# A change to a kernel

A Trainium2 kernel in raw Bass. Each change is traced through the code before it is run; then its result is given, and at the end why.

## The inputs

From the reference program:

~~~python
D_MODEL = 1024
BATCH = 1
SEQ = 512
DEPTH = 1
CHUNK = 64
N_META = 16
N_PAD = CHUNK - N_META
EPS = 1e-6
SSD_EXPAND = 2
SSD_D_INNER = SSD_EXPAND * D_MODEL
SSD_HEAD_DIM = 64
SSD_N_HEADS = SSD_D_INNER // SSD_HEAD_DIM
SSD_N_GROUPS = 8
SSD_HEADS_PER_GROUP = SSD_N_HEADS // SSD_N_GROUPS
SSD_D_STATE = 128
SSD_CONV_W = 4
SSD_CONV_DIM = SSD_D_INNER + 2 * SSD_N_GROUPS * SSD_D_STATE
SC_WIDTH = D_MODEL
SC_CONV_W = 3
N_BRANCH = 2
PEER_HEADS = 8
PEER_N_KEYS = 128
PEER_N_EXPERTS = PEER_N_KEYS * PEER_N_KEYS
PEER_D_KEY = 256
PEER_HALF = PEER_D_KEY // 2
PEER_TOPK = 16
PEER_BLOCK = CHUNK
PROJ_SIZES = (
    SSD_D_INNER,
    SSD_D_INNER,
    SSD_N_GROUPS * SSD_D_STATE,
    SSD_N_GROUPS * SSD_D_STATE,
    SSD_N_HEADS,
    SC_WIDTH,
    SC_WIDTH,
    SC_WIDTH,
    N_BRANCH * D_MODEL,
)
PROJ_TOTAL = sum(PROJ_SIZES)
N_HEADS_A = 8
N_KV_A = 2
HEAD_DIM_A = 64
WINDOW = 128
BLOCK = 128
N_HEADS_B = 8
QK_NOPE = 64
QK_ROPE = 32
V_DIM_B = 64
Q_LORA = 256
def setup_inputs(seed=0):
    out = dict(first_inputs(seed))
    for name, value in second_inputs(seed + 1).items():
        if name != "x":
            out[name + "_2"] = value
    return out
def setup_inputs(seed=0):
    import zlib
    import numpy as np
    out = dict(_drawn_inputs(seed))
    spreads = {}
    factors = {'ssd_conv_b': 3.0,
     'ssd_d': 3.41,
     'q_a_norm_2': 8.0,
     'kv_a_norm_2': 5.047,
     'post_norm_mix_2': 10.119,
     'pre_norm_mlp_2': 36.752,
     'post_norm_mlp_2': 52.94,
     'sinks_2': 7.207}
    for name, (base, spread) in spreads.items():
        noise = np.random.default_rng([zlib.crc32(name.encode()), seed]).standard_normal(out[name].shape)
        drawn = base * np.exp(spread * noise) if base else spread * noise
        out[name] = __import__('jax').numpy.asarray(drawn.astype(out[name].dtype))
    for name, factor in factors.items():
        out[name] = (out[name] * factor).astype(out[name].dtype)
    return out
~~~

## The kernel

This version passes the check below. Parts that the changes do not touch are left out, as marked.

~~~python
from contextlib import ExitStack
import concourse.bass as bass
import numpy as np
from concourse import mybir
F32 = mybir.dt.float32
BF16 = mybir.dt.bfloat16
I32 = mybir.dt.int32
U32 = mybir.dt.uint32
ALU = mybir.AluOpType
ACT = mybir.ActivationFunctionType
AX = mybir.AxisListType.X
ds = bass.ds
# ... lines 13 to 15 left out
S = 512
NT = S // P
TT = 2
TOK = TT * P
META = 16
L = META + S
# ... lines 22 to 29 stand in the diff
HPG = HEADS // GROUPS
GW = HPG * HDIM
CONV_TAPS, SC_TAPS = 4, 3
# ... lines 33 to 40 left out
PH, NKEY, TOPK = 8, 128, 16
SLOTS = PH * TOPK
class Chain:
    def __init__(self, eng, sem):
        self.eng, self.sem, self.base, self.n = eng, sem, 0, 0
# ... lines 46 to 52 left out
        self.wait()
    def enter(self, i, per):
        self.saved, self.per, self.base, self.n = self.base + self.n, per, i * per + (self.base + self.n), 0
# ... lines 56 to 66 stand in the diff
        made[0] += 1
        return f"{name}_{made[0]}"
    def sem(name, keep=False):
        s = nc.alloc_semaphore(unique(name))
        if not keep:
            in_phase.append(s)
        return s
# ... lines 74 to 80 left out
    def sbuf(ctx, name, shape, dt=F32):
        return ctx.enter_context(nc.sbuf_tensor(unique(name), shape, dt))
    def psum(ctx, name, shape, dt=F32):
# ... lines 84 to 89 stand in the diff
    ones = sbuf(top, "ones", [P, P])
    hidden = sbuf(top, "hidden", [P, P], BF16)
    eps = sbuf(top, "eps", [P, 1])
    const_init, const_ready = sem("const_init"), sem("const_ready")
    with nc.Block() as block:
# ... lines 95 to 113 left out
    def norm_turn(tag, src, gain_dram, dst, off, load=None, meta=None, row_gain_dram=None, keep=None, turn=True,
                  bg=None):
        n_tiles = src.shape[1]
        with ExitStack() as ctx:
# ... lines 118 to 121 left out
            normed = keep if keep is not None else sbuf(ctx, tag + "normed", [P, n_tiles, D])
# ... lines 123 to 131 left out
            meta_loaded, gain_loaded = sem(tag + "meta_loaded"), sem(tag + "gain_loaded", keep=True)
# ... lines 133 to 138 left out
            with nc.Block() as block:
                @block.sync
                def _(sp):
                    if load is not None:
                        for i in range(n_tiles):
                            sp.dma_start(src[:, i, :], load[i * P:(i + 1) * P, :]).then_inc(loaded[i], 16)
                    if row_gain is not None:
                        sp.dma_start(row_gain[:], row_gain_dram.partition_broadcast(P).rearrange(
                            "p a d -> p (a d)")).then_inc(row_gain_in, 16)
                    if meta is not None:
                        sp.dma_start(meta[:, :], t["meta_tokens"]).then_inc(meta_loaded, 16)
                @block.gpsimd
                def _(pool):
                    if gain is not None:
                        pool.dma_start(gain[:], gain_columns(gain_dram, KD),
                                       allow_slow_non_contiguous=True).then_inc(gain_loaded, 16)
                    if bg:
                        bg.gather(pool)
# ... lines 157 to 178 left out
                def _(dve):
                    chain = Chain(dve, step)
                    for n, (x, y, i, rows) in enumerate(parts):
# ... lines 182 to 188 stand in the diff
                                                     ALU.mult).then_inc(scaled, 1)
                        else:
                            dve.tensor_scalar(y, x, scale[0:rows, i:i + 1], None, ALU.mult).then_inc(scaled, 1)
# ... lines 192 to 239 left out
    h = sbuf(top, "h", [P, NT, D])
    part_h = [h[:, i * TT:(i + 1) * TT, :] for i in range(2)]
    u1 = sbuf(top, "u", [P, TT, D])
    chosen1, weight1 = sbuf(top, "chosen", [P, TT, SLOTS], I32), sbuf(top, "weight", [P, TT, SLOTS])
    first = ExitStack()
    with first:
        uT = sbuf(first, "uT", [P, KD, L])
        with ExitStack() as ctx:
            x_in = sbuf(ctx, "x_in", [P, NT, D])
# ... lines 249 to 254 stand in the diff
            xs = sbuf(mixed, "xs", [P, NT, INNER])
            xs_meta = sbuf(mixed, "xs_meta", [META, INNER])
            bt = sbuf(mixed, "bt", [P, NT, GROUPS * STATE])
            bt_meta = sbuf(mixed, "bt_meta", [META, GROUPS * STATE])
            bf = sbuf(mixed, "bf", [P, GROUPS, L])
            cf = sbuf(mixed, "cf", [P, GROUPS, L])
# ... lines 261 to 269 stand in the diff
        z0, z1 = z[:, 0:TT, :], z[:, TT:NT, :]
        wide = lambda x: x.rearrange("p m (a b) -> p (m a) b", b=TOK)
        def tail_of_one(half, yT, gates, slab, xT, bg, plan):
            if bg:
                bg.plan(plan[0])
            merge(nc, t, sem, sbuf, psum, ident, uT, z[:, half * TT:(half + 1) * TT, :], yT, gates, part_h[half], half, bg)
# ... lines 276 to 278 left out
            norm_turn("ffn_", part_h[half], None, xT, 0, row_gain_dram=t["ln_ffn"], keep=u[half], bg=bg)
# ... lines 280 to 282 left out
            route(nc, t, sem, sbuf, psum, slab_loader, ident, xT, slab, chosen[half], weight[half], bg)
            end_phase()
        with ExitStack() as ctx:
            yT = sbuf(ctx, "yT", [P, INNER // P, TOK])
# ... lines 287 to 296 stand in the diff
    def block_two(half, seen, bg, plans):
        x = part_h[half]
# ... lines 299 to 303 left out
        norm_turn("final_", x, None, None, 0, row_gain_dram=t["ln_final"].rearrange("(a d) -> a d", a=1), keep=x,
# ... lines 305 to 348 left out
    with ExitStack() as ctx:
        seen = []
        bg_ctx = ExitStack()
        with bg_ctx:
# ... lines 353 to 358 stand in the diff
            scratch_too):
    w_in = t["w_in"][0]
    with ExitStack() as ctx:
        slab = [sbuf(ctx, f"in_slab{i}", [P, KD, SLAB]) for i in range(2)]
        wdt = sbuf(ctx, "wdt", [P, KD, HEADS])
        taps = sbuf(ctx, "conv_taps", [P, 32, CONV_TAPS])
# ... lines 365 to 374 left out
        small, dt_landed = sem("conv_small_landed", keep=True), sem("wdt_landed", keep=True)
# ... lines 376 to 386 left out
        with nc.Block() as block:
            @block.sync
            def _(sp):
                slab_loader(sp, [s[:] for s in slab], landed, product, NT,
                            [(lambda s: w3[:, :, ds(s * SLAB + O_XS, SLAB)], 8),
                             (lambda s: w3[:, :, ds(s * SLAB + O_Z, SLAB)], 4)])
            @block.gpsimd
            def _(pool):
                pool.dma_start(taps[:], t["ssd_conv_w"][0].rearrange("(j p) k -> p j k", p=P),
                               allow_slow_non_contiguous=True).then_inc(small, 16)
                pool.dma_start(bias[:], t["ssd_conv_b"].rearrange("a (j p) -> p (a j)", p=P),
                               allow_slow_non_contiguous=True).then_inc(small, 16)
                pool.dma_start(wdt[:], w3[:, :, O_DT:O_DT + HEADS]).then_inc(dt_landed, 16)
                for b in pre:
                    pool.memset(b[:, 0:CONV_TAPS - 1], 0.0).then_inc(cleared, 1)
            @block.tensor
            def _(pe):
                def product_tile(i, j):
# ... lines 405 to 409 left out
                    for h in range(2):
                        for k in range(KD):
                            ins = pe.matmul(pair[j % 2][:, h, 0:HALF], slab[s][:, k, c:c + P],
                                            uT[:, k, h * HALF:(h + 1) * HALF], start=k == 0, stop=k == KD - 1)
# ... lines 414 to 429 left out
                for j in range(8):
                    product_tile(2, j)
                    if j:
                        turn_tile(2, j - 1, bf[:, j - 1, :])
                product_tile(3, 0)
                turn_tile(2, 7, bf[:, 7, :])
# ... lines 436 to 439 left out
                for m in range(NT + 1):
                    rows = P if m < NT else META
                    at = META + m * P if m < NT else 0
                    for k in range(KD):
                        ins = pe.matmul(dt_bank[0:rows, m, :], uT[:, k, at:at + rows], wdt[:, k, :],
# ... lines 445 to 447 left out
                for i in range(2):
                    for s in range(2):
                        pe.wait_ge(landed[s], 64 + (i + 1) * 16)
                        for m in range(NT):
# ... lines 452 to 454 left out
                            for k in range(KD):
                                ins = pe.matmul(pair[m // 2][:, m % 2, :], uT[:, k, META + m * P:META + (m + 1) * P],
# ... lines 457 to 459 left out
            def _(act):
# ... lines 461 to 468 left out
                def act_tile(i, j, dst, turned_before=True):
# ... lines 470 to 472 left out
                    act.activation(dst, acc[j % 2][:], ACT.Silu, bias=bias[:, ds(i * 8 + j, 1)]).then_inc(act_done, 1)
# ... lines 474 to 481 left out
                tiles(2, lambda j: bf[:, j, :], False)
                tiles(3, lambda j: cf[:, j, :], False)
                for i in range(2):
                    for s in range(2):
                        for m in range(NT):
                            act.wait_ge(product, 32 + (i * 2 + s) * NT + (m + 1))
                            act.activation(z[:, m, ds(i * 2 * SLAB + s * SLAB, SLAB)], pair[m // 2][:, m % 2, :],
                                           ACT.Silu).then_inc(z_used, 1)
            @block.vector
            def _(dve):
                chain = Chain(dve, conv_step)
                dve.wait_ge(small, 32)
                def conv_tile(i, j):
# ... lines 495 to 499 left out
                    chain.link(dve.tensor_scalar(a[:], b[:, 0:L], taps[:, ds(w, 1), 0], None, ALU.mult))
                    for k in range(1, CONV_TAPS):
                        ins = dve.scalar_tensor_tensor(a[:], b[:, k:k + L], taps[:, ds(w, 1), k], a[:],
                                                       ALU.mult, ALU.add)
# ... lines 504 to 518 left out
                for i in range(2):
                    tiles(i, lambda j: xs[:, :, ds((i * 8 + j) * P, P)], lambda j: xs_meta[:, ds((i * 8 + j) * P, P)])
                tiles(2, lambda j: bt[:, :, j * P:(j + 1) * P], lambda j: bt_meta[:, j * P:(j + 1) * P])
# ... lines 522 to 526 left out
def scan(nc, t, sem, sbuf, psum, consts, z, xs, xs_meta, bt, bt_meta, bf, cf, dt, scratch):
# ... lines 528 to 530 left out
    RING = 4
    with ExitStack() as ctx:
# ... lines 533 to 579 left out
        with nc.Block() as block:
            @block.sync
            def _(sp):
                for i, name in enumerate(("ssd_dt_bias", "ssd_a_log", "ssd_d")):
                    sp.dma_start(rows[:, i, :], t[name][0:1, :].partition_broadcast(P)[:, 0, :]).then_inc(rows_in, 16)
            @block.gpsimd
            def _(pool):
# ... lines 587 to 597 left out
                with pool.Fori(0, NT) as c:
                    chain.enter(c, GROUPS)
                    for g in range(GROUPS):
# ... lines 601 to 609 left out
                        pool.tensor_copy(b_now[:, g % RING, :], bf[:, g, ds(c * P + META, P)])
                        pool.tensor_copy(c_now[:, g % RING, :], cf[:, g, ds(c * P + META, P)])
                        pool.tensor_copy(bt_now[:, g % RING, :], chunk(bt[:, :, g * STATE:(g + 1) * STATE], c))
# ... lines 613 to 622 left out
            def _(act):
# ... lines 624 to 640 left out
                def square_group(c, g):
                    act.wait_ge(y_ready, c * GROUPS + (GROUPS + g + 1))
                    act.wait_ge(squared, c * GROUPS + (g + 1))
                    act.activation(square[:], chunk(z[:, :, g * GW:(g + 1) * GW], c), ACT.Square,
                                   accum_out=ssq[:, ds(c * GROUPS + g, 1)]).then_inc(squared, 1)
# ... lines 646 to 659 left out
            def _(dve):
# ... lines 661 to 664 left out
                for n, (d, x, a) in enumerate(each(dt, soft[0], soft[1])):
                    chain.link(dve.tensor_tensor(x, d, bias[n], ALU.add))
                    dve.scalar_tensor_tensor(a, x, -1.0, x, ALU.mult, ALU.max).then_inc(abs_ready, 1)
                for n, (w, e) in enumerate(each(soft[1], soft[2])):
                    dve.wait_ge(exp_ready, n + 1)
                    dve.tensor_scalar(w, e, 1.0, None, ALU.add).then_inc(one_ready, 1)
                for n, (x, w, e, l) in enumerate(each(soft[0], soft[1], soft[2], soft[3])):
# ... lines 672 to 675 left out
                    chain.link(dve.tensor_tensor(x, x, e, ALU.add))
# ... lines 677 to 679 left out
                    dve.tensor_tensor(x, x, l, ALU.add).then_inc(dt_ready, 1)
# ... lines 681 to 691 left out
                for n, (a, w, m, l) in enumerate(each(v[:, :, 0, :], v[:, :, 1, :], nacum, left)):
                    chain.link(dve.tensor_scalar(m, a, -1.0, None, ALU.mult))
                    dve.tensor_tensor(l, m, w, ALU.add).then_inc(left_ready, 1)
# ... lines 695 to 699 left out
                def finish_group(c, g):
# ... lines 701 to 705 left out
                    ychain.link(dve.tensor_tensor(y[:], y[:], yo[g % 2][:, 0, :], ALU.add))
                    ychain.link(dve.tensor_tensor(y[:], y[:], xskip[:, g % RING, :], ALU.add))
                    o = chunk(z[:, :, w], c)
                    dve.tensor_tensor(o, o, y[:], ALU.mult).then_inc(y_ready, 1)
                with dve.Fori(0, NT) as c:
                    ychain.enter(c, 4 * GROUPS)
                    for g in range(GROUPS):
# ... lines 713 to 721 left out
                        dve.tensor_tensor(state[:, w], state[:, w], grown[g % 2][:, 0:GW],
                                          ALU.add).then_inc(state_done, 1)
# ... lines 724 to 781 left out
class Experts:
    RING, PART = 16, 8
    def __init__(self, nc, t, sem, ctx, sbuf, u, h, chosen, weight):
        self.u, self.h, self.weight = u, h, weight
        self.picks = chosen[:].rearrange("p m n -> p (m n)")
# ... lines 787 to 789 left out
        self.dots = sbuf(ctx, "dots", [P, TT, SLOTS])
        self.gelu = sbuf(ctx, "dots_gelu", [P, TT, SLOTS])
        self.coef = sbuf(ctx, "coef", [P, TT, SLOTS])
# ... lines 793 to 798 stand in the diff
        self.goal = min(self.goal + n, self.all)
    def gather(self, pool, most=None):
        if self.sent == 0:
            pool.sem_inc(self.rows_used, self.RING)
# ... lines 803 to 805 left out
        while self.sent < end:
            table = self.sent // (TT * SLOTS)
            stop = min(end, (table + 1) * TT * SLOTS)
            first, at = self.sent, self.sent % (TT * SLOTS)
            with pool.Fori(0, (stop - first) // self.RING) as i:
                for part in range(self.RING // self.PART):
                    n = i * self.RING + (first + part * self.PART)
                    pool.wait_ge(self.rows_used, n + self.PART)
                    pool.tensor_copy(self.index[part][:], self.picks[:, ds(i * self.RING + (at + part * self.PART), self.PART)]
# ... lines 815 to 824 left out
    def activate(self, act):
        while self.active < TT and (self.active + 1) * SLOTS <= self.goal:
            m = self.active
            act.wait_ge(self.rows_used, self.RING + (m + 1) * SLOTS)
            act.activation(self.gelu[:, m, :], self.dots[:, m, :], ACT.Gelu).then_inc(self.gelu_ready, 1)
            self.active += 1
    def use(self, dve, n):
        end = min(self.done + n, self.goal)
        while self.done < end:
            section = self.done // SLOTS
            dot, m = section < TT, section % TT
            stop = min(end, (section + 1) * SLOTS)
            if not dot and self.done % SLOTS == 0:
                dve.wait_ge(self.gelu_ready, m + 1)
# ... lines 839 to 855 stand in the diff
        if dot:
# ... lines 857 to 865 stand in the diff
    w_in = t["w_in"][0].rearrange("(k p) n -> p k n", p=P)
    KI = INNER // P
# ... lines 868 to 871 left out
    with ExitStack() as ctx:
        slab = [sbuf(ctx, f"mix_slab{i}", [P, KD, SLAB]) for i in range(2)]
        gain = sbuf(ctx, "ssd_gain", [P, KI])
        taps = sbuf(ctx, "sc_taps", [P, KD, SC_TAPS])
# ... lines 876 to 882 left out
        gain_in, taps_in, x_in = (sem(x, keep=True) for x in ("ssd_gain_in", "sc_taps_in", "x_again_in"))
# ... lines 884 to 905 left out
        with nc.Block() as block:
            @block.sync
            def _(sp):
                for n, src in enumerate(sources):
                    if n >= 2:
                        sp.wait_ge(product, 2 * (n - 1))
                    dst = wide(n % 2) if SSD <= n < SHORT else slab[n % 2][:]
                    sp.dma_start(dst, src).then_inc(landed[n % 2], 16)
            @block.gpsimd
            def _(pool):
                pool.dma_start(gain[:], t["ssd_norm"].rearrange("a (j p) -> p (a j)", p=P),
                               allow_slow_non_contiguous=True).then_inc(gain_in, 16)
                pool.dma_start(taps[:], t["sc_conv_w"][0].rearrange("(j p) k -> p j k", p=P),
                               allow_slow_non_contiguous=True).then_inc(taps_in, 16)
                pool.dma_start(h, t["x"][0, half * TOK:(half + 1) * TOK, :].rearrange("(m p) d -> p m d", p=P)
                               ).then_inc(x_in, 16)
                if bg:
                    bg.gather(pool)
            @block.tensor
            def _(pe):
# ... lines 926 to 932 left out
                with pe.Fori(0, 2) as i:
                    for s in range(2):
                        pe.wait_ge(landed[s], i * 16 + 16)
                        for q in range(2):
                            pe.wait_ge(gates_used, i * 4 + (2 * s + q + 1))
                            for j in range(2):
                                c = (2 * q + j) * P
                                for k in range(KD):
                                    ins = pe.matmul(turned[2 * s + q][:, j, :], slab[s][:, k, c:c + P], uT[:, k, own],
# ... lines 942 to 953 left out
                for n in range(CONV, SSD):
                    pe.wait_ge(landed[n % 2], 16 * (n // 2 + 1))
                    for q in range(2):
                        conv = (n - CONV) % 3 < 2
                        tiles(r, lambda j, k: slab[n % 2][:, k, (2 * q + j) * P:(2 * q + j + 1) * P],
                              lambda k: uT[:, k, before_c if conv else own], KD, W if conv else TOK)
# ... lines 960 to 982 left out
            def _(act):
# ... lines 984 to 989 left out
                with act.Fori(0, 2) as i:
                    for p_ in range(4):
                        act.wait_ge(product, i * 4 + (p_ + 1))
                        act.activation(gates[:, ds(i * 8 + 2 * p_, 2), :], turned[p_][:], ACT.Sigmoid
# ... lines 994 to 1003 left out
            def _(dve):
                chain = Chain(dve, step)
                if bg:
                    bg.use(dve, BG_MERGE[0])
                dve.wait_ge(taps_in, 16)
                for s in range(2):
                    for q in range(2):
# ... lines 1011 to 1015 left out
                        for j in (2 * q, 2 * q + 1):
                            w = 4 * s + j
                            chain.mark(dve.tensor_scalar(vT[:, w, :], prod[:, j, 0:TOK], taps[:, w, 0:1], None, ALU.mult))
                        chain.wait()
                        for k in range(1, SC_TAPS):
                            for j in (2 * q, 2 * q + 1):
                                w = 4 * s + j
                                chain.mark(dve.scalar_tensor_tensor(vT[:, w, :], prod[:, j, k:k + TOK],
                                                                    taps[:, w, k:k + 1], vT[:, w, :], ALU.mult, ALU.add))
                            chain.wait()
                        if bg:
                            bg.use(dve, BG_MERGE[1])
                    for q in range(2):
# ... lines 1029 to 1031 left out
                        if bg:
                            bg.use(dve, BG_MERGE[2])
                dve.wait_ge(gates_used, 12)
                for n in range(SSD, SHORT):
# ... lines 1036 to 1039 left out
                    if bg:
                        bg.use(dve, BG_MERGE[3])
                for n in range(SHORT, OUT):
                    for q in range(2):
# ... lines 1044 to 1049 left out
                        dve.tensor_tensor(o, o, gated[:], ALU.add).then_inc(dve_used, 1)
                        if bg:
                            bg.use(dve, BG_MERGE[4])
                dve.wait_ge(x_in, 16)
                for n in range(OUT, OUT + 2):
                    for m in range(TT):
# ... lines 1056 to 1064 stand in the diff
    with ExitStack() as ctx:
        keys = sbuf(ctx, "keys", [P, Q, P])
        keysT = sbuf(ctx, "keysT", [P, Q, P])
# ... lines 1068 to 1078 left out
        pairs_rest = sbuf(ctx, "pairs_rest", [P, PH, TOPK * TOPK])
        top_ = sbuf(ctx, "pairs_top", [P, PH, TOPK])
        pos = sbuf(ctx, "pairs_pos", [P, PH, TOPK], U32)
        half_pos = sbuf(ctx, "half_pos", [P, 2, SLOTS], U32)
        half_posf = sbuf(ctx, "half_posf", [P, 2, SLOTS])
        count = sbuf(ctx, "count16", [P, TOPK])
        key_no = sbuf(ctx, "key_no", [P, 2, SLOTS])
        expsum = sbuf(ctx, "route_expsum", [P, PH])
        keys_in, counted = sem("keys_in", keep=True), sem("counted")
# ... lines 1088 to 1092 left out
        with nc.Block() as block:
            @block.sync
            def _(sp):
                slab_loader(sp, slab, landed, scores_done, 4,
                            [(lambda s: w_q[:, :, ds(s * SLAB, SLAB)], 4)])
            @block.gpsimd
            def _(pool):
                pool.dma_start(keys[:], t["peer_sub_keys"][0].rearrange("h j k d -> k (h j) d")).then_inc(keys_in, 16)
                pool.iota(count[:], [[1, TOPK]], base=0, channel_multiplier=0,
                          allow_small_or_imprecise_dtypes=True).then_inc(counted, 1)
                if bg:
                    bg.gather(pool)
            @block.tensor
            def _(pe):
# ... lines 1107 to 1114 left out
                def score_tile(i, j):
                    pe.wait_ge(q_used, i * 8 + (j + 1 + 2))
                    pe.wait_ge(scores_used, i * 8 + (j + 1))
                    for m in range(TT):
                        ins = pe.matmul(scores[j % 2][:, m, :], qT[j % 2][:, m * P:(m + 1) * P],
                                        keysT[:, ds(i * 8 + j, 1), :].rearrange("p a k -> p (a k)"),
                                        start=True, stop=True)
                    ins.then_inc(scores_done, 1)
                with pe.Fori(0, 2) as i:
                    for j in range(8):
# ... lines 1125 to 1128 left out
                        for k in range(KD):
                            ins = pe.matmul(product[j % 2][:, 0:TOK], slab[j // 4][:, k, c:c + P], uT[:, k, :],
# ... lines 1131 to 1157 left out
                if bg:
                    bg.activate(act)
            @block.vector
# ... lines 1161 to 1167 stand in the diff
                    for r in range(n):
# ... lines 1169 to 1174 stand in the diff
                    for r in range(n):
                        chain.mark(dve.max_index(at_(r)[:, 8:16], best_(r)[:, 8:16], rest_(r)))
                    chain.wait()
                for i in range(2):
                    for j in range(8):
                        dve.wait_ge(scores_used, i * 8 + (j + 1 + 2))
                        sixteen(TT, lambda r: best_now[:, r, :], lambda r: at_now[:, r, :],
                                lambda r: score[j % 2][:, r, :], lambda r: rest[:, r, :])
                        dve.tensor_copy(best[:, :, ds((i * 8 + j) * TOPK, TOPK)], best_now[:]).then_inc(searched, 1)
                        chain.mark(dve.tensor_copy(at[:, :, ds((i * 8 + j) * TOPK, TOPK)], at_now[:]))
                        dve.wait_ge(searched, i * 8 + (j + 1 + 2))
                        chain.wait()
                        if bg:
                            bg.use(dve, BG_ROUTE[0])
                dve.wait_ge(counted, 1)
                wide = lambda x: x[:].rearrange("p h (a b) -> p h a b", b=TOPK)
                for m in range(TT):
                    row = lambda x: x[:, ds(m, 1), :].rearrange("p a (h j n) -> p (a h) j n", j=2, n=TOPK)
                    b, a = row(best), row(at)
                    chain.link(dve.tensor_tensor(wide(pairs),
# ... lines 1195 to 1201 stand in the diff
                    dve.tensor_tensor(top_[:], top_[:], expsum[:].unsqueeze(2).to_broadcast([P, PH, TOPK]),
                                      ALU.subtract).then_inc(centred, 1)
                    p = pos[:].rearrange("p h k -> p (h k)")
# ... lines 1205 to 1208 left out
                    for half in range(2):
                        hit = pairs[:].rearrange("p h (k n) -> p (h k) n", n=TOPK)
                        chain.link(dve.tensor_tensor(
                            hit, half_posf[:, half, :].unsqueeze(2).to_broadcast([P, SLOTS, TOPK]),
                            count[:].unsqueeze(1).to_broadcast([P, SLOTS, TOPK]), ALU.is_equal))
                        hit = wide(pairs)
                        chain.link(dve.tensor_tensor(
# ... lines 1216 to 1221 stand in the diff
                    dve.wait_ge(exped, m + 1)
                    chain.link(dve.tensor_reduce(expsum[:], top_[:], AX, ALU.add))
                    chain.link(dve.reciprocal(expsum[:], expsum[:]))
                    chain.link(dve.tensor_tensor(
                        weight[:, ds(m, 1), :].rearrange("p a (h k) -> p (a h) k", k=TOPK), top_[:],
# ... lines 1227 to 1233 stand in the diff
Q_LORA, KV_LORA = 256, 128
WA = HA * DA
LATENT = DA * KVA + Q_LORA + KV_LORA + ROPE
# ... lines 1237 to 1240 left out
def project_two(nc, t, sem, sbuf, psum, slab_loader, xT, gates, qaT, kaT, latent, twice, bg):
    w_in = t["w_in_2"][0].rearrange("(k p) n -> p k n", p=P)
    REST = O2_END - O2_KA
    with ExitStack() as ctx:
# ... lines 1245 to 1253 left out
        with nc.Block() as block:
            @block.sync
            def _(sp):
                sp.dma_start(rest[:], w_in[:, :, O2_KA:O2_END]).then_inc(rest_in, 16)
                slab_loader(sp, [s[:] for s in slab], landed, product, 2,
                            [(lambda s: w_in[:, :, ds(s * SLAB, SLAB)], 4)])
                sp.wait_ge(product, 6)
                sp.dma_start(slab[0][:], w_in[:, :, O2_QA:O2_QA + SLAB]).then_inc(landed[0], 16)
            @block.gpsimd
            def _(pool):
                if bg:
                    bg.gather(pool, bg.RING)
                pool.wait_ge(rest_in, 16)
                for j in range(KVA):
                    pool.tensor_copy(twice[:, :, j, :].rearrange("p k (a d) -> p k a d", a=2),
                                     rest[:, :, j * DA:(j + 1) * DA].unsqueeze(2).to_broadcast([P, KD, 2, DA])
                                     ).then_inc(twice_ready, 1)
                if bg:
                    bg.gather(pool)
# ... lines 1273 to 1307 left out
            def _(act):
                act.sem_inc(drained, 4)
                with act.Fori(0, 2) as i:
                    for n in range(4):
                        act.wait_ge(product, i * 4 + (n + 1))
                        act.activation(gates[:, ds(i * 8 + 2 * n, 2), :], bank[n][:], ACT.Sigmoid).then_inc(drained, 1)
# ... lines 1314 to 1328 left out
            def _(dve):
                if bg:
                    bg.use_rest(dve)
def latent_heads(nc, t, sem, sbuf, psum, ident, eps, latent, qbT, kbT, values, half, bg):
# ... lines 1333 to 1341 left out
    with ExitStack() as ctx:
# ... lines 1343 to 1363 left out
        pos_in, gain_in = (sem(x, keep=True) for x in ("pos_in", "lat_gain_in"))
# ... lines 1365 to 1371 left out
        with nc.Block() as block:
            @block.sync
            def _(sp):
                sp.dma_start(wq[:], t["w_q_b_2"][0].rearrange("(k p) n -> p k n", p=P)).then_inc(w_in, 16)
                sp.dma_start(wkv[:], t["w_kv_b_2"][0]).then_inc(w_in, 16)
            @block.gpsimd
            def _(pool):
                pool.dma_start(pos_i[:], t["positions_2"][:, half * TOK:(half + 1) * TOK].rearrange(
                    "a (m p) -> p (a m)", p=P),
                               allow_slow_non_contiguous=True).then_inc(pos_in, 16)
                pool.dma_start(gain[:, 0:2], t["q_a_norm_2"].rearrange("a (j p) -> p (a j)", p=P),
                               allow_slow_non_contiguous=True).then_inc(gain_in, 16)
                pool.dma_start(gain[:, 2:3], t["kv_a_norm_2"].rearrange("a (j p) -> p (a j)", p=P),
                               allow_slow_non_contiguous=True).then_inc(gain_in, 16)
                for i in range(H2):
                    pool.memset(freq[:, i:i + 1], float(freqs[i])).then_inc(freq_set, 1)
                if bg:
                    bg.gather(pool)
# ... lines 1390 to 1419 left out
            def _(dve):
# ... lines 1421 to 1473 left out
                for m in range(TT):
# ... lines 1475 to 1481 left out
                    dve.tensor_tensor(x2, part[2][:, m:m + 1], part[3][:, m:m + 1], ALU.add).then_inc(roped, 1)
# ... lines 1483 to 1521 left out
def attend(nc, t, sem, sbuf, psum, consts, qaT, qbT, seen, outA, outB, half, bg):
# ... lines 1523 to 1528 left out
        kind, m, _ = units[u]
        m += half * TT
        return list(range(max(m - 1, 0), m + 1)) if kind == "A" else list(range(m + 1))
    with ExitStack() as ctx:
# ... lines 1533 to 1535 left out
        row = sbuf(ctx, "pos_row", [P, S])
# ... lines 1537 to 1556 left out
        with nc.Block() as block:
            @block.sync
            def _(sp):
                sp.dma_start(pos_i[:], t["positions_2"][:, half * TOK:(half + 1) * TOK].rearrange("a (m p) -> p (a m)", p=P),
                             allow_slow_non_contiguous=True).then_inc(pos_in, 16)
                sp.dma_start(row_i[:], t["positions_2"].partition_broadcast(P).rearrange("p a n -> p (a n)")).then_inc(row_in, 16)
                sp.dma_start(sink[:], t["sinks_2"].partition_broadcast(P).rearrange("p a n -> p (a n)")).then_inc(sink_in, 16)
            @block.gpsimd
            def _(pool):
                pool.wait_ge(dist_ready, 1)
                pool.affine_select(out=dist[:, :, 0, :], in_=dist[:, :, 0, :], compare_op=ALU.is_gt, fill=FAR, base=0,
                                   pattern=[[0, TT], [1, P]], channel_multiplier=-1).then_inc(masked, 1)
                pool.affine_select(out=dist[:, :, 1, :], in_=dist[:, :, 1, :], compare_op=ALU.is_ge, fill=FAR, base=0,
                                   pattern=[[0, TT], [-1, P]], channel_multiplier=1).then_inc(masked, 1)
                if bg:
                    bg.gather(pool)
# ... lines 1573 to 1656 left out
            def _(dve):
# ... lines 1658 to 1663 left out
                chain.mark(dve.tensor_copy(row[:], row_i[:]))
                chain.wait()
                for m in range(TT):
                    for k in range(2):
                        at = max(half * TT + m - 1 + k, 0)
                        chain.mark(dve.tensor_scalar(neg[:, m, k, :], row[:, at * P:(at + 1) * P], pos[:, m:m + 1], None,
# ... lines 1670 to 1673 left out
                def stats(u):
# ... lines 1675 to 1677 left out
                    if kind == "A":
# ... lines 1679 to 1682 left out
                        chain.link(dve.scalar_tensor_tensor(e[u % 2][:, 0:n], far, -slope / SA, s_bank[u % 2][:, 0:n],
                                                            ALU.mult, ALU.add))
# ... lines 1685 to 1690 left out
                def norm(u):
# ... lines 1692 to 1694 left out
                    if kind == "A":
                        chain.link(dve.tensor_tensor(total[:, u:u + 1], total[:, u:u + 1], sunk[:, u:u + 1], ALU.add))
# ... lines 1697 to 1705 left out
                for u in range(N + 4):
                    if u < N:
                        stats(u)
                    if 0 <= u - 1 < N:
                        norm(u - 1)
# ... lines 1711 to 1717 stand in the diff
    KW = WA // P
    with ExitStack() as ctx:
        slab = [sbuf(ctx, f"out2_slab{i}", [P, KD * SLAB]) for i in range(3)]
# ... lines 1721 to 1724 left out
        with nc.Block() as block:
            @block.sync
            def _(sp):
                for i, name in enumerate(("w_o_a_2", "w_o_b_2")):
                    sp.dma_start(slab[i][:].rearrange("p (k n) -> p k n", k=KW),
                                 t[name][0].rearrange("(k p) n -> p k n", p=P)).then_inc(landed[i], 16)
                for i in range(2):
                    if i:
                        sp.wait_ge(product, KD // 2)
                    sp.dma_start(slab[(2 + i) % 3][:].rearrange("p (k n) -> p k n", k=KD),
                                 w_out[:, :, i * SLAB:(i + 1) * SLAB]).then_inc(landed[2 + i], 16)
            @block.gpsimd
            def _(pool):
                if bg:
                    bg.gather(pool)
# ... lines 1740 to 1766 left out
            def _(dve):
                for n in range(KD):
                    dve.wait_ge(product, n + 1)
                    g = gates[:, 2 * n:2 * n + 2, :]
                    if n < KD // 2:
                        dve.tensor_tensor(g, g, bank[n % 4][:], ALU.mult).then_inc(drained, 1)
                    else:
                        dve.tensor_tensor(g, g, bank[n % 4][:], ALU.mult).then_inc(used, 1)
                        dve.wait_ge(used, n - KD // 2 + 1)
# ... lines 1776 to 1782 stand in the diff
            def _(act):
                for n in range(KD, KD + 2 * TT):
                    act.wait_ge(product, n + 1)
                    i, m = (n - KD) // TT, n % TT
                    act.activation(mixed[:, m, i * SLAB:(i + 1) * SLAB], bank[n % 4][:].rearrange("p a b -> p (a b)"),
                                   ACT.Copy).then_inc(drained, 1)
                if bg:
                    bg.activate(act)
def norm_add(nc, sem, sbuf, tag, src, gain_dram, h, eps, bg, out=None):
    with ExitStack() as ctx:
# ... lines 1793 to 1798 left out
        with nc.Block() as block:
            @block.sync
            def _(sp):
                sp.dma_start(gain[:], gain_dram.partition_broadcast(P).rearrange("p a d -> p (a d)")).then_inc(gain_in, 16)
                if out is not None:
                    for m in range(TT):
                        sp.wait_ge(added, m + 1)
                        sp.dma_start(out[m * P:(m + 1) * P, :], h[:, m, :]).then_inc(stored, 16)
                    sp.wait_ge(stored, 16 * TT)
            @block.gpsimd
            def _(pool):
                if bg:
                    bg.gather(pool)
            @block.scalar
            def _(act):
                for m in range(TT):
                    act.activation(square[:], src[:, m, :], ACT.Square, accum_out=ss[:, m:m + 1]).then_inc(squared, 1)
                    act.wait_ge(squared, m + 1)
                    act.activation(root[:, m:m + 1], ss[:, m:m + 1], ACT.Sqrt, scale=1.0 / D, bias=eps[:]).then_inc(rooted, 1)
                if bg:
                    bg.activate(act)
            @block.vector
            def _(dve):
                chain = Chain(dve, step)
                dve.wait_ge(gain_in, 16)
                for m in range(TT):
# ... lines 1825 to 1830 left out
                    dve.tensor_tensor(h[:, m, :], h[:, m, :], term[m % 2][:], ALU.add).then_inc(added, 1)
                    if bg:
                        bg.use(dve, 3)
                if bg:
                    bg.use_rest(dve)
def mlp(nc, t, sem, sbuf, psum, slab_loader, xT, y, bg):
# ... lines 1837 to 1842 left out
    with ExitStack() as ctx:
# ... lines 1844 to 1852 left out
        with nc.Block() as block:
            @block.sync
            def _(sp):
                slab_loader(sp, up_slab, landed, up_done, 2, [(lambda s: w_up[:, :, ds(s * SLAB, SLAB)], FF // SLAB)])
                for s in range(KF // PER):
                    if s < 2:
                        sp.wait_ge(up_done, 2 * (FF // SLAB + s - 1))
                    else:
                        sp.wait_ge(down_done, s - 1)
                    sp.dma_start(down_slab[s % 2], w_down[:, s * PER:(s + 1) * PER, :]).then_inc(landed[s % 2], 16)
            @block.gpsimd
            def _(pool):
                if bg:
                    bg.gather(pool)
# ... lines 1867 to 1891 left out
            def _(act):
                act.sem_inc(relu_done, 4)
                for n in range(PAIRS):
                    o = upT[:, 2 * n:2 * n + 2, :]
                    act.wait_ge(up_done, n + 1)
                    act.activation(o, bank[n % 4][:], ACT.Relu).then_inc(relu_done, 1)
                    act.wait_ge(relu_done, n + 1 + 4)
                    act.activation(o, o, ACT.Square).then_inc(squared, 1)
                if bg:
                    bg.activate(act)
                act.wait_ge(down_done, KF // PER)
                for m in range(TT):
                    for side in range(2):
                        act.activation(y[:, m, side * 512:(side + 1) * 512], down[2 * m + side][:], ACT.Copy)
            @block.vector
            def _(dve):
                if bg:
                    bg.use_rest(dve)
# ... lines 1910 to 1914 left out
def kernel(**inputs):
# ... lines 1916 to 1924 left out
    build(nc, t, out)
    r = run_bass_kernel_spmd(nc, [arrays], core_ids=[0])
    return r.results[0]["out"]
~~~

## The check

Each version is built for the chip and then run in the instruction-level simulator with its race detector on. The run must end, and the outputs must be finite and agree with the reference within bounds. A version can fail by a data race, a semaphore race, a deadlock, NaN or inf, wrong values, a read of memory that it has not written, or a refusal by the build. The simulator fills memory that was never written with NaN and refuses most reads of bytes that still belong to an earlier tile.

## Change 1, to the kernel above

~~~diff
--- before.py
+++ after.py
@@ -22,8 +22,8 @@
 HALF = L // 2
 EPS = 1e-6
 SLAB = 512
-PLAN_MERGE, PLAN_FFN = 200, 8
-PLAN_TWO = (6, 6, 90, 20, 100, 48, 6, 6)
+PLAN_MERGE, PLAN_FFN = 236, 20
+PLAN_TWO = (10, 10, 85, 40, 120, 60, 10, 10)
 NEG = -1.0e30
 INNER = 2048
 HEADS, HDIM, GROUPS, STATE = 32, 64, 8, 128
@@ -56,11 +56,11 @@
     def leave(self, count):
         assert self.n == self.per, (self.n, self.per)
         self.base, self.n = self.saved + count * self.per, 0
-def build(nc, t, out):
+def build(nc, t, out, taps=None, upto=99):
     top = ExitStack()
     with top:
-        return _program(nc, t, out, top)
-def _program(nc, t, out, top):
+        return _program(nc, t, out, top, taps or {}, upto)
+def _program(nc, t, out, top, taps, upto):
     in_phase, cleared = [], []
     made = [0]
     def unique(name):
@@ -84,6 +84,16 @@
         return ctx.enter_context(nc.psum_tensor(unique(name), shape, dt))
     def cols(x, i, n):
         return x[:, ds(i, n)]
+    tap_sem = nc.alloc_semaphore("tapped") if taps else None
+    tap_n = [0]
+    def tap(name, ap):
+        if name in taps:
+            with nc.Block() as block:
+                @block.sync
+                def _(sp):
+                    sp.dma_start(taps[name], ap, allow_slow_non_contiguous=True).then_inc(tap_sem, 16)
+                    tap_n[0] += 16
+                    sp.wait_ge(tap_sem, tap_n[0])
     ident = sbuf(top, "ident", [P, P])
     identb = sbuf(top, "identb", [P, P], BF16)
     upper = sbuf(top, "upper", [P, P])
@@ -182,7 +192,7 @@
                         dve.wait_ge(root_ready, n + 1)
                         chain.link(dve.reciprocal(scale[0:rows, i:i + 1], root[0:rows, i:i + 1]))
                         if bg:
-                            bg.use(dve, 2)
+                            bg.use(dve, 3)
                         if row_gain is not None:
                             dve.wait_ge(row_gain_in, 16)
                             dve.scalar_tensor_tensor(y, x, scale[0:rows, i:i + 1], row_gain[:], ALU.mult,
@@ -249,6 +259,9 @@
             meta_in = sbuf(ctx, "meta_in", [META, D])
             norm_turn("mix_", x_in, t["ln_mix"], uT, META, load=t["x"][0], meta=meta_in)
             end_phase()
+        tap("uT", uT[:])
+        if upto <= 1:
+            return
         z = sbuf(first, "z", [P, NT, INNER])
         mixed = ExitStack()
         with mixed:
@@ -261,9 +274,21 @@
             dt = sbuf(mixed, "dt", [P, NT + 1, HEADS])
             project(nc, t, sem, sbuf, psum, slab_loader, ident, uT, z, xs, xs_meta, bt, bt_meta, bf, cf, dt, h, u1)
             end_phase()
+            tap("xs", xs[:])
+            tap("xs_meta", xs_meta[:])
+            tap("bt", bt[:])
+            tap("bf", bf[:])
+            tap("cf", cf[:])
+            tap("z", z[:])
+            tap("dt", dt[:, 0:NT, :])
+            if upto <= 2:
+                return
             scan(nc, t, sem, sbuf, psum, (ident, identb, upper, ones, hidden, eps),
                  z, xs, xs_meta, bt, bt_meta, bf, cf, dt, h)
             end_phase()
+            tap("y", z[:])
+            if upto <= 3:
+                return
         chosen = [chosen1, sbuf(first, "chosen", [P, TT, SLOTS], I32)][::-1]
         weight = [weight1, sbuf(first, "weight", [P, TT, SLOTS])][::-1]
         u = [u1, sbuf(first, "u", [P, TT, D])][::-1]
@@ -287,10 +312,18 @@
             gates = sbuf(ctx, "gates", [P, 2 * KD, TOK])
             tail_of_one(0, yT, gates, [x[:].rearrange("p a b -> p (a b)").rearrange("p (k n) -> p k n", k=KD)
                                        for x in (yT, gates)], sbuf(ctx, "ffn_uT", [P, KD, TOK]), None, None)
+        tap("h", h[:])
+        tap("chosen", chosen[0][:])
+        tap("weight", weight[0][:])
+        if upto <= 4:
+            return
         with ExitStack() as ctx:
             bg = Experts(nc, t, sem, ctx, sbuf, u[0], part_h[0], chosen[0], weight[0])
             slabs = [x.rearrange("p m n -> p (m n)").rearrange("p (k n) -> p k n", k=KD) for x in (z0, z1)]
             tail_of_one(1, wide(z0), wide(z1), slabs, uT[:, :, 0:TOK], bg, (PLAN_MERGE, PLAN_FFN, bg.all))
+    tap("h2", h[:])
+    if upto <= 5:
+        return
     def keys_and_values(ctx):
         return (sbuf(ctx, "kaT", [P, KVA, TOK]), sbuf(ctx, "latent", [P, TT, LATENT]),
                 sbuf(ctx, "kbT", [QB, HB, TOK]), sbuf(ctx, "values", [P, TT, HB, VB]))
@@ -353,6 +386,9 @@
             seen.append(keys_and_values(ctx))
             bg = Experts(nc, t, sem, bg_ctx, sbuf, u1, part_h[1], chosen1, weight1)
             block_two(0, seen, bg, PLAN_TWO + (bg.all,))
+        tap("h3", h[:])
+        if upto <= 6:
+            return
         seen.append(keys_and_values(ctx))
         block_two(1, seen, None, ())
 def project(nc, t, sem, sbuf, psum, slab_loader, ident, uT, z, xs, xs_meta, bt, bt_meta, bf, cf, dt, scratch,
@@ -793,6 +829,7 @@
         self.landed = [sem(f"rows_landed{i}", keep=True) for i in range(self.RING)]
         self.index_ready, self.index_taken, self.rows_used, self.gelu_ready, self.coef_ready = (
             sem(x, keep=True) for x in ("index_ready", "index_taken", "rows_used", "gelu_ready", "coef_ready"))
+        self.summed = sem("experts_summed", keep=True)
         self.all = 2 * TT * SLOTS
         self.goal = self.sent = self.done = self.active = 0
     def plan(self, n):
@@ -839,17 +876,23 @@
                 dve.tensor_tensor(self.coef[:, m, :], self.gelu[:, m, :], self.weight[:, m, :],
                                   ALU.mult).then_inc(self.coef_ready, 1)
                 dve.wait_ge(self.coef_ready, m + 1)
+                stop = self.done + 2
             loops = (stop - self.done) // self.RING
             if loops > 1:
                 with dve.Fori(0, loops) as i:
                     for s in range(self.RING):
-                        self._one(dve, dot, m, self.done + s, i)
+                        self._one(dve, dot, m, self.done + s, i, in_loop=True)
                 self.done += loops * self.RING
             else:
                 for n in range(self.done, stop):
                     self._one(dve, dot, m, n, 0)
                 self.done = stop
-    def _one(self, dve, dot, m, n, i):
+            if not dot and self.done % SLOTS == 0:
+                dve.wait_ge(self.rows_used, self.done + self.RING)
+                dve.tensor_tensor(self.h[:, m, :], self.h[:, m, :], self.u[:, m, :], ALU.add
+                                  ).then_inc(self.summed, 1)
+                dve.wait_ge(self.summed, m + 1)
+    def _one(self, dve, dot, m, n, i, in_loop=False):
         s = n % self.RING
         dve.wait_ge(self.landed[s], i * 16 + (n // self.RING + 1) * 16)
         row, column = self.rows[s][:], i * self.RING + n % SLOTS
@@ -857,9 +900,13 @@
             dve.scalar_tensor_tensor(row, row, 1.0, self.u[:, m, :], ALU.mult, ALU.mult,
                                      accum_out=self.dots[:, m, ds(column, 1)]).then_inc(self.rows_used, 1)
         else:
-            dve.wait_ge(self.rows_used, i * self.RING + (n + self.RING))
-            dve.scalar_tensor_tensor(self.h[:, m, :], row, self.coef[:, m, ds(column, 1)], self.h[:, m, :],
-                                     ALU.mult, ALU.add).then_inc(self.rows_used, 1)
+            o = (self.u if n % 2 else self.h)[:, m, :]
+            dve.wait_ge(self.rows_used, i * self.RING + (n + self.RING - 1))
+            if n % SLOTS == 1 and not in_loop:
+                dve.tensor_scalar(o, row, self.coef[:, m, 1:2], None, ALU.mult).then_inc(self.rows_used, 1)
+            else:
+                dve.scalar_tensor_tensor(o, row, self.coef[:, m, ds(column, 1)], o, ALU.mult,
+                                         ALU.add).then_inc(self.rows_used, 1)
     def use_rest(self, dve):
         self.use(dve, self.goal - self.done)
 def merge(nc, t, sem, sbuf, psum, ident, uT, z, yT, gates, h, half, bg):
@@ -1056,9 +1103,11 @@
                         o = h[:, m, (n - OUT) * SLAB:(n - OUT + 1) * SLAB]
                         dve.wait_ge(product, 2 * n + m + 1)
                         dve.tensor_tensor(o, o, pair[m % 2][:, 0, :], ALU.add).then_inc(dve_used, 1)
+                        if bg:
+                            bg.use(dve, BG_MERGE[5])
                 if bg:
                     bg.use_rest(dve)
-BG_MERGE = (80, 4, 4, 8, 6)
+BG_MERGE = (64, 9, 9, 12, 7, 5)
 def route(nc, t, sem, sbuf, psum, slab_loader, ident, uT, slab, chosen, weight, bg):
     w_q = t["peer_w_q"][0].rearrange("(k p) n -> p k n", p=P)
     Q = 2 * PH
@@ -1161,7 +1210,7 @@
             def _(dve):
                 chain = Chain(dve, step)
                 dve.sem_inc(searched, 2)
-                def sixteen(n, best_, at_, vals, rest_):
+                def sixteen(n, best_, at_, vals, rest_, between=0):
                     for r in range(n):
                         chain.mark(dve.max(best_(r)[:, 0:8], vals(r)))
                     chain.wait()
@@ -1169,6 +1218,8 @@
                         chain.mark(dve.max_index(at_(r)[:, 0:8], best_(r)[:, 0:8], vals(r)))
                         chain.mark(dve.match_replace(rest_(r), best_(r)[:, 0:8], vals(r), -3.0e38))
                     chain.wait()
+                    if bg and between:
+                        bg.use(dve, between)
                     for r in range(n):
                         chain.mark(dve.max(best_(r)[:, 8:16], rest_(r)))
                     chain.wait()
@@ -1195,7 +1246,7 @@
                                                  b[:, :, 0, :].unsqueeze(3).to_broadcast([P, PH, TOPK, TOPK]),
                                                  b[:, :, 1, :].unsqueeze(2).to_broadcast([P, PH, TOPK, TOPK]), ALU.add))
                     sixteen(PH, lambda r: top_[:, r, :], lambda r: pos[:, r, :], lambda r: pairs[:, r, :],
-                            lambda r: pairs_rest[:, r, :])
+                            lambda r: pairs_rest[:, r, :], between=BG_ROUTE[1])
                     if bg:
                         bg.use(dve, BG_ROUTE[1])
                     chain.link(dve.tensor_copy(expsum[:], top_[:, :, 0]))
@@ -1216,6 +1267,8 @@
                             hit, hit, a[:, :, half, :].unsqueeze(2).to_broadcast([P, PH, TOPK, TOPK]), ALU.mult))
                         chain.link(dve.tensor_reduce(key_no[:, half, :], pairs[:].rearrange("p h (k n) -> p (h k) n", n=TOPK),
                                                      AX, ALU.add))
+                        if bg:
+                            bg.use(dve, BG_ROUTE[1])
                     chain.link(dve.scalar_tensor_tensor(
                         chosen[:, ds(m, 1), :].rearrange("p a n -> p (a n)"), key_no[:, 0, :], float(NKEY),
                         key_no[:, 1, :], ALU.mult, ALU.add))
@@ -1227,7 +1280,7 @@
                         expsum[:].unsqueeze(2).to_broadcast([P, PH, TOPK]), ALU.mult))
                 if bg:
                     bg.use_rest(dve)
-BG_ROUTE = (6, 12)
+BG_ROUTE = (12, 8)
 HA, KVA, DA = 8, 2, 64
 HB, NOPE, ROPE, VB = 8, 64, 32, 64
 QB, KVB = NOPE + ROPE, NOPE + VB
@@ -1711,7 +1764,7 @@
                     if 0 <= u - 4 < N:
                         out(u - 4)
                     if bg:
-                        bg.use(dve, 3)
+                        bg.use(dve, 4)
                 if bg:
                     bg.use_rest(dve)
 def merge_two(nc, t, sem, sbuf, psum, outA, outB, gates, mixed, bg):
@@ -1776,7 +1829,7 @@
                         o = gates[:, 2 * n - KD:2 * n - KD + 2, :]
                         dve.tensor_tensor(o, o, g, ALU.add).then_inc(drained, 1)
                     if bg:
-                        bg.use(dve, 5)
+                        bg.use(dve, 6)
                 if bg:
                     bg.use_rest(dve)
             @block.scalar
~~~

### Trace

1. The diff in order.
- `PLAN_MERGE, PLAN_FFN` and `PLAN_TWO` get new row goals.
- `build` and `_program` gain `taps`, `upto`, and a `tap` helper with early returns.
- `norm_turn` uses 3 rows per tile instead of 2.
- `Experts` gains the semaphore `summed`.
- `use` forces `stop = self.done + 2` at the start of a summing section and adds `u` into `h` at its end.
- `_one` sends odd rows to `self.u` and even rows to `self.h`, and its wait is one lower.
- `merge`, `route`, `attend` and `merge_two` change how many rows they use, with new calls in `sixteen`, the key loop and merge's tail.

2. Taps. `kernel` calls `build(nc, t, out)`, so `taps or {}` is empty and `upto` is 99. `tap_sem` is None, `if name in taps` is false, and no `return` is taken. No instruction is emitted, and each tapped buffer is in scope where it is named.

3. Goals and the gather. `all` is 2·2·128 = 512 and the sections are 128 rows: 0 and 1 are dots, 2 and 3 sums. For the half-1 tail the goals become 236, 256, 512. Is a goal that is not a multiple of 16 sound? The rounding in `gather` (803-805) is left out. The old goal of 200 would leave the DVE without eight rows if it rounded down, so rounding up fits the passing code: 236 gives 240. The last part has n = 232 and waits `rows_used` >= 240. The counter starts at 16, so 224 used rows suffice, below the goal. For `PLAN_TWO` the running goals are 10, 20, 105, 145, 265, 325, 335, 345, 512. Goal 265 sends to 272, crossing the table at 256, where `stop = min(end, (table + 1) * TT * SLOTS)` splits it.

4. The forced pair. At done = 256, `stop` becomes 258, `loops` is 0, and rows 256 and 257 are issued unrolled. Could it overrun what was gathered? Overshoot past `end` is one row. In the half-1 tail section 2 opens in `route` with goal 512. In `block_two` it opens under goal 265 with 272 sent. Section 3 opens at 384 under goal 512 both times. The rows exist. If `done` passes `end`, `while self.done < end` simply ends.

5. Can row 1 of a section fall inside a `Fori`, which would add onto the old `u`? The pair always takes columns 0 and 1 together, so any loop starts at column 2 or later. A loop covers at most `stop - done`, so it ends within its section. Since RING is 16, `n % 2` holds the same parity on every trip, and `column = i * RING + n % SLOTS` is unchanged. The `not in_loop` test never drops an initial write.

6. The weaker wait, `n + self.RING - 1`. Before row n the counter can reach 16 + n, so the wait proves all but one earlier row complete.
- n = 256: 271, so rows through 254 are done. It writes `h`, and no dot touches `h`.
- n = 257: 272, rows through 255 done. It overwrites `u[:, 0, :]`, last read by dot 127.
- n = 258: 273, row 256 done, so `h` is settled.
- n = 259: 274, row 257 done, so `u` holds its first product.
- n = 383: 398, row 381 done, which is the last odd writer.

The only row possibly in flight has the other parity and touches the other buffer. Could the count be met by the wrong increment? The DVE queue is strict FIFO as the Trainium skill's TensorE page states, and its increments come from one engine; the pool's 16 arrive before any row can land, since `gather` issues `sem_inc` first. The skill's warning that a DRAIN does not protect a same-engine read after write is answered by this wait.

7. The close of a section. At done = 384 the code waits `rows_used` >= 400, which is 16 + 384, so every row is complete. Then `h[:, 0] += u[:, 0]`, and `summed` >= 1 follows. At 512 the wait is 528 and `summed` >= 2. Section 3 uses m = 1. `m` and `dot` come from the section before `done` advanced, so the close refers to the right row block. The total is even products in `h` plus odd products in `u`, a reordered float32 sum.

8. Does anyone else need `u`? The first `Experts` gets `u[0]` while half 1 writes `keep=u[half]` = `u[1]`, another tensor. The second gets `u1` during `block_two(0, ...)`, whose printed lines do not name it. `h` is split likewise: experts hold the opposite `part_h`. No collision appears.

9. Operands. `tensor_scalar(o, row, self.coef[:, m, 1:2], None, ALU.mult)` has a [P,1] scalar in SBUF, legal on VectorE. `coef` was computed and waited by `coef_ready` just above. The final `tensor_tensor` has two SBUF tensors starting at partition 0. No SBUF is added; one kept semaphore per `Experts` is added, two in all.

10. Gelu order in the half-1 tail. `route` on the DVE may reach 384 early: with 12 rows per search, about eleven searches go from 256 to 388. It then waits `gelu_ready` >= 2, while `route`'s `bg.activate(act)` stands at the end of the scalar stream. Is m = 1 activated before? At goal 256 in the `ffn_` phase `(self.active + 1) * SLOTS <= self.goal` holds, provided `norm_turn` calls `activate` and finishes its rows. Those lines (157-178, 192-239) are left out. The old plan of 8 against 4 rows used per norm suggests a `use_rest` there, though it does not prove it.

11. Gelu order in block two. Against the call sizes, 265 suits `attend` (36 iterations at 4 rows) and 145 `latent_heads`. In `attend`, done runs from 145 by 4: after 27 calls it is 253, and the 28th reaches 256 and needs `gelu_ready` >= 1. Only an activation in the preceding phase, at goal 145, avoids a wait on the tail of `attend`'s own scalar stream. The scalar tail of `latent_heads` is left out; `route`, `merge_two`, `norm_add` and `mlp` all end with `bg.activate(act)`. The new goals, just over 128 and exactly or just over 256, fit that each phase activates what its goal covers. No printed line shows a cycle. Section 3 opens in the last phase, after `attend` has m = 1 in its goal.

12. The new calls inside vector code. In `sixteen` the call follows `chain.wait()`, so no marked write is pending, and `bg.use` does not touch `chain`. The key-loop call follows `chain.link`, and merge's follows `then_inc(dve_used, 1)`. All stand in Python loops, so no `Fori` nests. They wait only on `landed`, which the pool feeds without needing later vector work of these phases.

13. Weighing. The riskiest new access is the overlapped read of `u` and `h` by alternating rows; `dve.wait_ge(self.rows_used, i * self.RING + (n + self.RING - 1))` closes it, and the wait on `self.done + self.RING` closes the final addition. The remaining doubt is a deadlock over `gelu_ready` if an unseen phase does not activate. The forecast is a pass.

Verdict before the run: it passes the check (chance of passing: 83 in 100).

### Result

The version passed the check.

## Why change 1 passed

A near version deadlocked:

~~~text
DeadlockException: Deadlock detected!
simulate(): machine quiescent with 7 timeline(s) still parked — deadlock:
  Core 0: DVE waits for ACT, ACT waits for DVE.
  The program has branches, so an instruction said to be still to come may never run.
  Core 0: DVE is stuck at I-7820 (TensorTensor, kernel.py:876): gelu_ready_269 (Sem213) is 1 and must be >= 2. ACT I-7133 (Activation, kernel.py:866) would add 1, but comes 13 instructions after I-7115, where ACT is stuck.
[cut]
~~~

From that version to this one:

~~~diff
--- before.py
+++ after.py
@@ -23,5 +23,5 @@
 EPS = 1e-6
 SLAB = 512
-PLAN_MERGE, PLAN_FFN = 212, 12
+PLAN_MERGE, PLAN_FFN = 236, 20
 PLAN_TWO = (10, 10, 85, 40, 120, 60, 10, 10)
 NEG = -1.0e30
@@ -1108,5 +1108,5 @@
                 if bg:
                     bg.use_rest(dve)
-BG_MERGE = (60, 8, 8, 11, 6, 5)
+BG_MERGE = (64, 9, 9, 12, 7, 5)
 def route(nc, t, sem, sbuf, psum, slab_loader, ident, uT, slab, chosen, weight, bg):
     w_q = t["peer_w_q"][0].rearrange("(k p) n -> p k n", p=P)
@@ -1281,5 +1281,5 @@
                 if bg:
                     bg.use_rest(dve)
-BG_ROUTE = (14, 10)
+BG_ROUTE = (12, 8)
 HA, KVA, DA = 8, 2, 64
 HB, NOPE, ROPE, VB = 8, 64, 32, 64
~~~

It could most easily have broken in `route`. At row 384 `use` executes `dve.wait_ge(self.gelu_ready, m + 1)` with m = 1, while `route`'s `bg.activate(act)` ends its scalar stream. Safety needs the second Gelu issued earlier, and `activate` allows it only if `(self.active + 1) * SLOTS <= self.goal`, that is, a goal of 256.

`PLAN_MERGE, PLAN_FFN = 236, 20` gives exactly 256 before `route`. The near version's 212 + 12 gives 224, so only m = 0 was activated. With 14 rows a search, `route` went from 224 to 378 in eleven calls, and the twelfth crossed 384.

The message matches: DVE stuck at I-7820, the `coef` product, with `gelu_ready` 1 and needing 2; ACT's I-7133 would add it but comes 13 instructions after I-7115, where ACT is stuck, the two waiting for each other. The pace alone is not the cure: 12 rows from 224 would reach 416 within sixteen searches (not run).

The kernel before the change also stopped at 208, but its 6 rows a search reached only 304, and the printed 12 a block 328, so 384 came late. The rule comes from the code and the message.

On a chip. No chip run of this version is shown, and a pass in the simulator leaves that open.

The trace in hindsight. Step 10 decided it: it asked whether m = 1 is activated before `route` and found that goal 256 permits it. Its answer rested on left-out `norm_turn` lines. The pass, with the near run, settles that an activation comes early enough; that it stands in `norm_turn` is likely.

Step 12 is false: "They wait only on `landed`". `use` also waits on `gelu_ready`, `coef_ready`, `rows_used` and `summed`. From 256, sixteen searches of 12 reach 448, and four calls of 8 in each of two blocks reach 512, so the added calls run summing rows, which wait on `rows_used`, and the section's close, which waits on `summed`.

Step 3's rounding and step 11's phase assignment were guesses; the pass settles that no deadlock follows from them. Step 11 is also wrong that `mlp` ends with `bg.activate(act)`: in its scalar stream `act.wait_ge(down_done, KF // PER)` and the `ACT.Copy` activations come after that call. The other recounted figures hold.

To carry over. When background work is re-paced across phases, compute the running goal at each phase's start and the rows at which the consumer waits on the other engine (here on `gelu_ready`); check that the producer's instruction for that row is issued in an earlier phase or, where it stands at the end of the same phase's stream, that the consumer reaches the row only after the work that this stream waits for.
